# A change to a kernel

A Trainium2 kernel in raw Bass. Each change is traced through the code before it is run; then its result is given, and at the end why.

## The inputs

From the reference program:

~~~python
D_MODEL = 2048
BATCH = 1
SEQ = 256
DEPTH = 2
CHUNK = 64
N_META = 16
Q_BLOCK = 128
N_MIXERS = 2
RMS_EPS = 1e-6
DA_HEADS = 8
DA_HEAD_DIM = D_MODEL // (2 * DA_HEADS)
DA_V_DIM = 2 * DA_HEAD_DIM
ROPE_THETA = 500000.0
ROPE_DIM = DA_HEAD_DIM // 4
POOL_WINDOWS = (2, 4, 8, 16)
POOL_GROUPS = len(POOL_WINDOWS)
POOL_GROUP_DIM = D_MODEL // POOL_GROUPS
N_ATTN_LAYERS = (DEPTH + 1) // 2
N_POOL_LAYERS = DEPTH // 2
DEPTH_2 = 1
PLE_DIM = 256
NORM_EPS = 1e-6
RW_HEADS = 16
RW_HEAD_DIM = 64
RW_WIDTH = RW_HEADS * RW_HEAD_DIM
RW_DECAY_LORA = 64
RW_A_LORA = 64
RW_GATE_LORA = 160
RW_GN_EPS = 64e-5
RW_COLS = 3 * RW_WIDTH + RW_DECAY_LORA + RW_A_LORA + RW_GATE_LORA
RW_SPLITS = (RW_WIDTH, 2 * RW_WIDTH, 3 * RW_WIDTH, 3 * RW_WIDTH + RW_DECAY_LORA, 3 * RW_WIDTH + RW_DECAY_LORA + RW_A_LORA)
MLA_HEADS = 8
MLA_Q_RANK = 512
MLA_KV_RANK = 512
MLA_NOPE = 128
MLA_ROPE = 64
MLA_V = 128
MLA_COLS = MLA_Q_RANK + MLA_KV_RANK + MLA_ROPE
ROPE_BASE = 10000.0
D_FF = 5632
def setup_inputs(seed=0):
    out = dict(first_inputs(seed))
    for name, value in second_inputs(seed + 1).items():
        if name != "x":
            out[name + "_2"] = value
    return out
def setup_inputs(seed=0):
    import zlib
    import numpy as np
    out = dict(_drawn_inputs(seed))
    spreads = {}
    factors = {'pre_mix_norm_2': 2.904,
     'rw_w2_2': 8.0,
     'rw_k_k_2': 7.636,
     'rw_lnx_w_2': 35.959,
     'rw_lnx_b_2': 36.711,
     'mla_q_norm_2': 8.0,
     'mla_kv_norm_2': 8.0,
     'post_mix_norm_2': 5.35,
     'pre_ffn_norm_2': 4.68,
     'conv_b_2': 4.758,
     'post_ffn_norm_2': 22.845,
     'ple_norm_2': 30.396}
    for name, (base, spread) in spreads.items():
        noise = np.random.default_rng([zlib.crc32(name.encode()), seed]).standard_normal(out[name].shape)
        drawn = base * np.exp(spread * noise) if base else spread * noise
        out[name] = __import__('jax').numpy.asarray(drawn.astype(out[name].dtype))
    for name, factor in factors.items():
        out[name] = (out[name] * factor).astype(out[name].dtype)
    return out
~~~

## The kernel

This version passes the check below. Parts that the changes do not touch are left out, as marked.

~~~python
from contextlib import ExitStack
import math
import numpy as np
import concourse.bass as bass
from concourse import mybir
F32 = mybir.dt.float32
F32R = mybir.dt.float32r
I32 = mybir.dt.int32
ALU = mybir.AluOpType
ACT = mybir.ActivationFunctionType
AX = mybir.AxisListType
P = 128
D = 2048
META = 16
SEQ = 256
ROWS = META + SEQ
# ... lines 17 to 19 left out
RAW = 4
BOTH = slice(META, ROWS)
HEADS = 8
HEAD_V = 256
LAM_INIT = 0.8 - 0.6 * math.exp(-0.3 * 0)
EPS = 1e-6
POOL_WINDOWS = (2, 4, 8, 16)
RW_WIDTH = 1024
RW_N = 64
# ... lines 29 to 32 left out
MLA_SCALE = 192 ** -0.5
# ... lines 34 to 39 left out
FIRST_SLOT, N_SLOTS = {}, 0
for _name, _count in SLOTS_OF:
    FIRST_SLOT[_name] = N_SLOTS
# ... lines 43 to 53 left out
CONSTS_OF = [("ident", 128), ("ones", 128), ("head_ones", 128)]
CONSTS_FIRST = [("rope_cos", ROWS), ("rope_sin", ROWS)]
# ... lines 56 to 63 left out
def stage_consts():
# ... lines 65 to 72 left out
    base = fill(CONSTS_OF, {"ident": np.eye(P), "ones": np.ones((P, P)), "head_ones": head})
# ... lines 74 to 91 left out
        self.engine, self.sem, self.n, self.turn, self.per = engine, sem, 0, None, 0
    def did(self, instruction):
        instruction.then_inc(self.sem, 1)
        self.n += 1
        self.settle()
# ... lines 97 to 104 left out
class Chip:
    def __init__(self, nc, ctx):
# ... lines 107 to 111 left out
        self.xa = [self.sb(ctx, f"xa_{x}", [P, KT, ROWS], F32R) for x in ("hi", "lo")]
# ... lines 113 to 115 left out
        self.consts = self.sb(ctx, "consts", [P, columns(CONSTS_OF)[1]])
        self.small = self.sb(ctx, "small", [P, 64])
        self.ps = ctx.enter_context(nc.psum_tensor("banks", [P, 8, 512], F32))
        self.raw_full = [self.sem(f"raw_full{i}") for i in range(RAW)]
    def sb(self, ctx, name, shape, dt=F32):
        return ctx.enter_context(self.nc.sbuf_tensor(name + "_sb", shape, dt))
    def sem(self, name):
        if name not in self.names:
            self.names[name] = self.ctx.enter_context(self.nc.semaphore(name))
        return self.names[name]
    def const(self, name):
        a, b = columns(CONSTS_OF)[0][name]
        return self.consts[:, a:b]
    def param(self, name, k, rows=P):
        return self.params[0:rows, PARAM[name] + k:PARAM[name] + k + 1]
def wide(table, n):
    return table.unsqueeze(1).to_broadcast([P, n, table.shape[1]])
HALVES = (slice(0, 2), slice(2, 4))
def hi_part(c, act, n, x):
    act.copy(c.w_hi[n % RAW][:, HALVES[x]], c.raw[n % RAW][:, HALVES[x]]).then_inc(c.sem("hi_done"), 1)
def split_hi(c, act, n, i=None, step=0):
# ... lines 137 to 142 stand in the diff
    dve.tensor_tensor(c.w_lo[n % RAW][:, half], c.raw[n % RAW][:, half], c.w_hi[n % RAW][:, half].bitcast(F32),
                      ALU.subtract).then_inc(c.sem("lo_done"), 1)
def split_lo(c, dve, n, i=None, step=0):
    for x in range(2):
        lo_part(c, dve, n, x, i, step)
def products(c, pe, n, x, tiles, outs, cols, first, last, i=None, step=0, ready=None, each=False, before=None, halves=(0, 1), used=True, single=None):
    w_hi, w_lo = c.w_hi[n % RAW], c.w_lo[n % RAW]
    x_hi, x_lo = x
    for half in halves:
# ... lines 152 to 178 left out
def banks(c, half, length):
    return [(j, c.ps[:, 4 * half + j, 0:length]) for j in range(4)]
def load_weights(c, sp, wall, h_aside):
    def loads(first, last):
        turns = (last - first) // RAW
        with sp.Fori(0, turns) as i:
            for s in range(RAW):
                sp.wait_ge(c.sem("slot_used"), i * RAW + (first + s - RAW + 1))
                sp.dma_start(c.raw[s][:], wall[i * RAW + (first + s)]).then_inc(c.raw_full[s], 16)
        for n in range(first + turns * RAW, last):
            sp.wait_ge(c.sem("slot_used"), n - RAW + 1)
            sp.dma_start(c.raw[n % RAW][:], wall[n]).then_inc(c.raw_full[n % RAW], 16)
# ... lines 191 to 219 left out
def kept_take(c, dve, t, g):
# ... lines 221 to 223 left out
    dve.tensor_tensor(c.h[:, g, 0:SEQ], c.ps[:, 6 + g % 2, 0:SEQ], t["rs"][:, BOTH], ALU.mult).then_inc(c.sem("gate_kept"), 1)
# ... lines 225 to 230 left out
def root(c, act, bank, out, cols, ready, value, done, width=D, eps="eps", at=0):
    act.wait_ge(ready, value)
    act.activation(out[:, cols], c.ps[:, bank, at:at + cols.stop - cols.start], ACT.Sqrt,
                   bias=c.eps[eps], scale=1.0 / width).then_inc(done, 1)
# ... lines 235 to 254 left out
def begin_act(c, act, cols, g_pre):
    def operand(kg):
        act.wait_ge(c.sem(f"h_in{kg}"), 16)
        for q in range(2 * kg, 2 * kg + 2):
            for k in range(2 * q, 2 * q + 2):
                act.activation(c.xa[0][:, k, cols], c.h[:, k, cols], ACT.Copy, scale=c.param(g_pre, k)).then_inc(c.sem("x_hi_ready"), 1)
    def squares(kg):
# ... lines 262 to 264 left out
    act.wait_ge(c.raw_full[0], 16)
# ... lines 266 to 272 left out
    squares(1)
    operand(2)
    squares(2)
    operand(3)
    split_hi(c, act, 2)
    squares(3)
    split_hi(c, act, 3)
PAIRS = KT // 2
def x_before(b):
# ... lines 282 to 288 stand in the diff
        if gained is not None:
            dve.wait_ge(c.sem("y_gained"), gained + 2 * q + 2)
        dve.tensor_tensor(yq, yq, wide(t["rs"][:, cols], 2), ALU.mult).then_inc(c.sem("y_scaled"), 1)
# ... lines 292 to 298 stand in the diff
        dve.wait_ge(c.sem("x_hi_ready"), KT * b + k + 1)
        if g_pre is None:
            m = dve.tensor_tensor(c.xa[1][:, k, cols], c.h[:, k, cols], c.xa[0][:, k, cols].bitcast(F32), ALU.subtract)
        else:
            m = dve.scalar_tensor_tensor(out=c.xa[1][:, k, cols], in0=c.h[:, k, cols], scalar=c.param(g_pre, k),
                                         in1=c.xa[0][:, k, cols].bitcast(F32), op0=ALU.mult, op1=ALU.subtract)
# ... lines 305 to 310 left out
    def low(q):
        if g_pre is None:
            pair = slice(2 * q, 2 * q + 2)
            dve.wait_ge(c.sem("x_hi_ready"), KT * b + 2 * q + 2)
            dve.tensor_tensor(c.xa[1][:, pair, cols], c.h[:, pair, cols], c.xa[0][:, pair, cols].bitcast(F32),
                              ALU.subtract).then_inc(c.sem("x_ready"), 1)
        else:
            low_one(2 * q, None)
# ... lines 319 to 324 stand in the diff
    updated_one(1, "h_ready")
    scaled(1)
    low_one(1, "x_ready")
    updated(1)
    for q in range(1, PAIRS):
# ... lines 330 to 333 left out
        if q in between:
            between[q]()
    low(PAIRS - 1)
def h_squares_dve(c, dve, st, b, cols):
# ... lines 338 to 340 left out
        st.did(dve.tensor_tensor(four(0), four(0), four(g), ALU.add))
    m = dve.tensor_tensor(c.y[:, 0:2, cols], c.y[:, 0:2, cols], c.y[:, 2:4, cols], ALU.add)
    if b:
# ... lines 344 to 350 stand in the diff
                act.wait_ge(c.sem("h_one"), b)
            else:
                act.wait_ge(c.sem("h_ready"), PAIRS * (b - 1) + q + 1)
            if g_pre is None:
                m = act.copy(c.xa[0][:, k, cols], c.h[:, k, cols])
            else:
                m = act.activation(c.xa[0][:, k, cols], c.h[:, k, cols], ACT.Copy, scale=c.param(g_pre, k))
            m.then_inc(c.sem("x_hi_ready"), 1)
        if g_pre is not None:
            act.activation(c.y[:, 2 * q:2 * q + 2, cols], c.h[:, 2 * q:2 * q + 2, cols], ACT.Square).then_inc(c.sem("h_squared"), 1)
        if q in between:
            between[q]()
# ... lines 363 to 367 left out
def h_sums_pe(c, pe, cols, squares):
    pe.wait_ge(c.sem("squares_ready"), squares)
    for bank, a, part in spare(cols):
        m = pe.matmul(c.ps[:, bank, a:a + part.stop - part.start], c.const("ones"), c.y[:, 0, part], start=True, stop=True)
    m.then_inc(c.sem("stats_done"), 1)
def pre_root_act(c, act, t, norm, cols):
    act.wait_ge(c.sem("stats_done"), norm + 1)
    for bank, a, part in spare(cols):
        m = act.activation(t["sd"][:, part], c.ps[:, bank, a:a + part.stop - part.start], ACT.Sqrt, bias=c.eps["eps"], scale=1.0 / D)
    m.then_inc(c.sem("root_done"), 1)
def pre_root_dve(c, dve, st, t, norm, cols):
    dve.wait_ge(c.sem("root_done"), norm + 1)
    st.did(dve.reciprocal(t["rs"][:, cols], t["sd"][:, cols]))
def keep_busy(c, pe, count, operand, bank):
# ... lines 382 to 389 stand in the diff
            h_sums_pe(c, pe, cols, squares)
# ... lines 391 to 397 stand in the diff
        pe.matmul(c.ps[:, bank, a:a + cols.stop - cols.start], c.const("ones"), t["acc"][:, j, cols], start=j == 0, stop=False)
def y_sums_end_pe(c, pe, t, base, cols, bank, a):
    for j in range(4):
        pe.wait_ge(c.sem("y_squared"), Y_SQUARED * (base // 4) + 3 + j + 1)
        m = pe.matmul(c.ps[:, bank, a:a + cols.stop - cols.start], c.const("ones"), t["sq"][:, j, cols], start=False, stop=j == 3)
    m.then_inc(c.sem("stats_done"), 1)
def y_stage_pe(c, pe, t, n0, x, cols, base, wait_x=None, ready=None, second=None, chunks=range(4)):
    for chunk in chunks:
        if chunk == 1 and second:
            second()
        if chunk >= 2:
            pe.wait_ge(c.sem("y_taken"), base + chunk - 1)
        for s in range(4):
            if chunk == 0 and wait_x:
# ... lines 412 to 423 stand in the diff
def sqrt_table(c, act):
    act.activation(c.small[:, 5:6], c.small[:, 4:5], ACT.Sqrt)
def y_take_act(c, act, chunk, done, cols, base, t, g_post):
    n, half = cols.stop - cols.start, 4 * (chunk % 2)
    bank = lambda j: c.ps[:, half + j, 0:n]
    if chunk == 2:
        act.wait_ge(c.sem("y_added"), Y_ADDED * (base // 4) + 1)
    if chunk < 3:
        act.wait_ge(c.sem("slot_used"), done)
        act.activation((t["sq"] if chunk else t["acc"])[:, :, cols], c.ps[:, half:half + 4, 0:n], ACT.Square).then_inc(c.sem("y_squared"), 1)
        for j in range(4):
            m = gained(c, act, chunk, j, cols, g_post, bank(j))
        m.then_inc(c.sem("y_taken"), 1)
        return
    sqrt_table(c, act)
    act.wait_ge(c.sem("y_added"), Y_ADDED * (base // 4) + 2)
    for j in range(4):
        if j < 3:
            act.wait_ge(c.sem("tile_done"), 3 * (base // 4) + j + 1)
        else:
            act.wait_ge(c.sem("slot_used"), done)
# ... lines 445 to 453 stand in the diff
    count = Y_ADDED * (base // 4)
    dve.wait_ge(c.sem("y_squared"), Y_SQUARED * (base // 4) + chunk + 1)
    dve.tensor_tensor(t["acc"][:, :, cols], t["acc"][:, :, cols], t["sq"][:, :, cols], ALU.add).then_inc(c.sem("y_added"), 1)
    dve.wait_ge(c.sem("y_added"), count + chunk)
    if chunk == 2:
        dve.tensor_tensor(t["acc"][:, 0:2, cols], t["acc"][:, 0:2, cols], t["acc"][:, 2:4, cols], ALU.add).then_inc(c.sem("y_added"), 1)
        if base == 12:
            return
        dve.wait_ge(c.sem("y_added"), count + 3)
        dve.tensor_tensor(t["acc"][:, 0, cols], t["acc"][:, 0, cols], t["acc"][:, 1, cols], ALU.add).then_inc(c.sem("y_added"), 1)
def y_stage_split(c, split, take, n0, begun=2, first=4):
# ... lines 465 to 477 left out
SCALE = 128 ** -0.5
def begin_load(c, t, sp, a):
    def slot(n):
        sp.dma_start(c.raw[n][:], a["weights"][n]).then_inc(c.raw_full[n], 16)
    def part(kg):
# ... lines 483 to 492 left out
    sp.dma_start(c.consts[:], a["consts"]).then_inc(c.sem("consts_in"), 16)
    sp.dma_start(t["first"][:], a["consts_first"]).then_inc(c.sem("consts_in"), 16)
    slot(3)
def attn_pe(c, t, pe):
    ps, S = c.ps, c.sem
# ... lines 498 to 515 left out
    def begin_sums():
# ... lines 517 to 520 left out
        m.then_inc(S("stats_done"), 1)
        pe.wait_ge(S("lam_steps"), 1)
        pe.matmul(ps[:, 4, 0:2], c.const("ones"), t["lam"][:, 0:2], start=True, stop=True).then_inc(S("lam_steps"), 1)
# ... lines 524 to 570 left out
                m = pe.matmul(ps[:, 5 if cur else 7, 0:ROWS], c.const("ones"), t["osq"][:, j, :], start=j == 0, stop=j == tiles - 1)
# ... lines 572 to 604 left out
def attn_act(c, t, act):
    ps, S = c.ps, c.sem
    begin_act(c, act, slice(0, ROWS), "pre0")
    def head(h, i, proj, cur, old):
# ... lines 609 to 622 left out
        if cur:
# ... lines 624 to 629 left out
            for comp in range(2):
                if comp and proj:
                    sp(6)
                for q, a, b, keys in BLOCKS:
                    s = SCORES_AT[q]
                    m = act.activation(t["p"][a:b, comp, q, 0:keys], ps[a:b, 4 + comp, s:s + keys], ACT.Exp,
                                       bias=t["st"][a:b, 6 + 3 * comp + q:7 + 3 * comp + q], scale=SCALE,
# ... lines 637 to 649 left out
        if old:
            w("osum_done", h - 1)
            act.activation(t["so"][:], ps[:, 5 if cur else 7, 0:ROWS], ACT.Sqrt, bias=c.eps["eps"],
                           scale=1.0 / HEAD_V).then_inc(S("oroot_done"), 1)
# ... lines 654 to 676 left out
    S = c.sem
# ... lines 678 to 683 left out
def attn_dve(c, t, dve, st):
    ps, S = c.ps, c.sem
    R = slice(0, ROWS)
# ... lines 687 to 706 left out
    def head(h, i, proj, cur, old):
# ... lines 708 to 710 left out
        if proj:
# ... lines 712 to 715 left out
            if h == 0:
                dve.wait_ge(S("root_done"), 1)
# ... lines 718 to 723 left out
            dve.tensor_tensor(t["qk"][:], ps[:, 0:4, 0:ROWS], wide(t["rs"][:], 4), ALU.mult).then_inc(S("keys_taken"), 1)
# ... lines 725 to 734 left out
                m = dve.tensor_reduce(t["st"][a:b, q:q + 4:3], ps[a:b, 4:6, s:s + keys], AX.X, ALU.max)
            st.did(m)
            dve.tensor_scalar(t["st"][:, 6:12], t["st"][:, 0:6], -SCALE, None, ALU.mult).then_inc(S("negmax_ready"), 1)
# ... lines 738 to 755 left out
            st.did(dve.tensor_scalar(t["st"][:, 21:24], t["st"][:, 21:24], t["lam"][:, 4:5], None, ALU.mult))
# ... lines 757 to 771 left out
            dve.tensor_tensor(c.y[:, bass.ds(at(2 * h, i, 2), 2), :], ps[:, 2:4, 0:ROWS], wide(t["rs"][:], 2),
                              ALU.mult).then_inc(S("g_ready"), 1)
# ... lines 774 to 809 left out
def mid_pe(c, t, pe):
    S = c.sem
    R = slice(0, ROWS)
    n0 = FIRST_SLOT["attn_out"]
    pe.wait_ge(S("z_lo_ready"), HEADS)
    t4 = lambda s: [(k, 4 * s + k) for k in range(4)]
    products(c, pe, n0 + 5, c.xb, t4(3), banks(c, 0, ROWS), R, False, True)
    products(c, pe, n0 + 6, c.xb, t4(2), banks(c, 1, ROWS), R, False, False)
# ... lines 818 to 824 stand in the diff
            products(c, pe, n + s, c.xa, [(k, 4 * s + k) for k in range(4)], banks(c, half, cols.stop - cols.start), cols,
                     s == 0, s == 3, i, 8)
    for g in range(2, 4):
        chunk(n0 + 4 * g, g - 2, g - 1, slice(POOL_FROM[g], ROWS))
# ... lines 829 to 831 left out
    for g in range(4):
        pe.wait_ge(S("pool_in_taken" if g < 2 else "pooled_done"), 7 + g if g < 2 else g - 1)
        pe.wait_ge(S("mixed_ready"), g + 1)
        products(c, pe, FIRST_SLOT["pool_group"] + g, c.xb, [(k, 4 * g + k) for k in range(4)],
                 banks(c, g % 2, SEQ), BOTH, True, True)
    n0 = FIRST_SLOT["pool_out"]
    pe.wait_ge(S("pooled_done"), 3)
    y_stage_pe(c, pe, t, n0, c.xa, BOTH, 4, lambda s: pe.wait_ge(S("pooled_ready"), s + 1))
MIXED_AT = {8: 0, 11: 1, 15: 2, 20: 3}
POOL_FROM = [ROWS - SEQ - width for width in POOL_WINDOWS]
def mid_act(c, t, act):
    S = c.sem
# ... lines 844 to 852 stand in the diff
        act.copy(c.xb[0][:, 4 * g:4 * g + 4, BOTH], t["mixed"][:, :, BOTH]).then_inc(S("mixed_hi"), 1)
    for m in range(4, 34):
        split_hi(c, act, n0 + m)
        if m == 6:
            pre_root_act(c, act, t, 2, R)
# ... lines 858 to 868 left out
    for g in range(4):
        split_hi(c, act, n0 + 34 + g)
        act.wait_ge(S("pooled_done"), g + 1)
# ... lines 872 to 880 stand in the diff
    for g, width in enumerate(POOL_WINDOWS):
        u = t["u"][g % 2]
        pool.wait_ge(S("pool_in_taken"), g + 1)
        if g == 1:
            pool.dma_start(t["positions"], a["positions"].partition_broadcast(P)).then_inc(S("late_in"), 16)
        src, flip, f = u, 0, POOL_FROM[g]
        for n in range(g + 1):
# ... lines 888 to 890 left out
            src, flip = dst, 1 - flip
# ... lines 892 to 896 left out
def mid_dve(c, t, dve, st):
    S, ps = c.sem, c.ps
    R = slice(0, ROWS)
    n0 = FIRST_SLOT["attn_out"]
    y_stage_split(c, lambda n: split_lo(c, dve, n), lambda chunk, n: y_add_dve(c, dve, chunk, R, 0, t), n0, 5, 6)
    boundary_dve(c, dve, st, t, 1, 1, R, "pre1", {2: lambda: split_lo(c, dve, n0 + 18), 4: lambda: split_lo(c, dve, n0 + 19)})
    n0 = FIRST_SLOT["pool_in"]
# ... lines 904 to 920 left out
            dve.tensor_tensor(out, ps[:, 4 * (chunk % 2):4 * (chunk % 2) + 4, 0:cols.stop - cols.start], wide(t["rs"][:, cols], 4),
                              ALU.mult).then_inc(S("pool_in_taken"), 1)
# ... lines 923 to 945 left out
    n0 = FIRST_SLOT["pool_out"]
# ... lines 947 to 960 left out
    for part in parts:
        st.did(dve.scalar_tensor_tensor(out=x[:], in0=turns[:], scalar=-part, in1=x[:], op0=ALU.mult, op1=ALU.add))
# ... lines 963 to 967 left out
    st.did(dve.scalar_tensor_tensor(out=x[:], in0=x[:], scalar=math.pi / 2, in1=t["turn"][:], op0=ALU.add, op1=ALU.subtract))
    dve.tensor_scalar(x[:], x[:], pi, -pi, ALU.min, ALU.max).then_inc(c.sem("angles_ready"), 1)
def shifted(c, dve, st, t, half, tiles, mu, mu_at, out, taken, first=None, behind=None):
# ... lines 971 to 973 left out
    dve.tensor_tensor(z[:, 0:tiles, 1:257], c.ps[:, 4 * half:4 * half + tiles, 0:SEQ], wide(t["rs"][:, BOTH], tiles),
                      ALU.mult).then_inc(c.sem(taken), 1)
# ... lines 976 to 999 left out
def norm_back(c, pe, t, src, count):
    pe.wait_ge(c.sem("norm_inverted"), count)
    for j in (0, 2, 1, 3):
        rows, unit_ = slice(64 * (j // 2), 64 * (j // 2) + 64), 64 * (j // 2) + 2 * (j % 2)
        for p in range(2):
            spread = c.const("ident")[rows, unit_ + p:unit_ + p + 1].to_broadcast([64, 64])
            m = pe.matmul(c.ps[64 * p:64 * p + 64, 2 + j // 2, 256 * (j % 2):256 * (j % 2) + 256], spread, src[rows, 0, :],
                          start=True, stop=True)
# ... lines 1008 to 1014 stand in the diff
    def head_sums(src, bank, done):
        for j in range(4):
            m = pe.matmul(ps[:, bank + j // 2, 256 * (j % 2):256 * (j % 2) + 256], ones, src[:, j, :], start=True, stop=True)
        m.then_inc(S(done), 1)
    for b in range(2):
# ... lines 1020 to 1117 left out
        for src, base in ((t["bt"], 0), (t["kt"], 2), (t["v"], 4)):
            for j in range(4):
                for cc in range(2):
                    out = ps[:, base + j // 2, 128 * (2 * (j % 2) + cc):128 * (2 * (j % 2) + cc) + 128]
                    part = src[:, j, 128 * cc:128 * cc + 128]
# ... lines 1123 to 1172 left out
def rw_act(c, t, act):
    ps, S = c.ps, c.sem
    n = FIRST_SLOT["rw_down"]
    half = lambda x: ps[:, x:x + 2, :].rearrange("p b (j r) -> p (b j) r", j=2)
# ... lines 1177 to 1191 left out
    for b in range(2):
# ... lines 1193 to 1199 left out
        for bank, out, name in ((0, t["w"], "w0"), (2, t["a"], "a0")):
            for j in range(4):
                m = act.activation(out[:, j, :], ps[:, bank + j // 2, 256 * (j % 2):256 * (j % 2) + 256], ACT.Sigmoid,
                                   bias=c.param(name, 4 * b + j))
# ... lines 1204 to 1218 left out
        for j in range(4):
            m = act.activation(t["r"][:, j, :], t["a"][:, j, :], ACT.Identity, scale=c.param("k_a", 4 * b + j),
                               bias=c.small[:, 8 + 4 * b + j:9 + 4 * b + j])
# ... lines 1222 to 1234 left out
        act.copy(t["bon"][:], half(2)).then_inc(S("bonus_taken"), 1)
        split_hi(c, act, n + 15)
        split_hi(c, act, n + 16)
        for level in range(1, 6):
            for g in range(2):
                v = 2 * (5 * b + level - 1) + g + 1
                act.wait_ge(S("tm_done"), v)
                act.copy(t["tt"][:, 8 * g:8 * g + 8, :], ps[:, g, :].rearrange("p (u i) -> p u i", u=8)).then_inc(S("t_ready"), 1)
# ... lines 1243 to 1248 left out
        for i, (dst, base) in enumerate(((t["nb"], 0), (t["nk"], 2), (t["nv"], 4))):
            act.wait_ge(S("turned_rw"), 3 * b + i + 1)
            act.copy(dst[:].rearrange("p (q u) i -> p q u i", q=2),
                     ps[:, base:base + 2, :].rearrange("p b (m q i) -> p q (b m) i", m=4, q=2)).then_inc(S("turned_taken"), 1)
        act.wait_ge(S("lv_done"), b + 1)
        act.copy(t["la"][:], ps[:, 0:2, :].rearrange("p b (u i) -> p (b u) i", u=8)).then_inc(S("lv_taken"), 1)
        split_hi(c, act, n + 20)
        for x in range(CHUNKS):
            q, v = slice(64 * (x % 2), 64 * (x % 2) + 64), CHUNKS * b + x + 1
            act.wait_ge(S("sa_done"), v)
            act.copy(t["sa"][q], ps[q, 0, :].rearrange("p (u i) -> p u i", u=8)).then_inc(S("sa_taken"), 1)
            act.wait_ge(S("yt_done"), v)
            act.copy(t["yt"][:, :, 64 * x:64 * x + 64], ps[:, 3, 0:256].rearrange("p (j i) -> p j i", j=4)).then_inc(S("yt_copied"), 1)
# ... lines 1262 to 1264 left out
        act.activation(t["sq"][:], t["yt"][:], ACT.Square).then_inc(S("centred_squared"), 1)
def rw_root(c, t, act, b):
    act.wait_ge(c.sem("vars_done"), b + 1)
    act.activation(t["sq"][:, 0, :], c.ps[:, 2, 0:SEQ], ACT.Sqrt, bias=c.eps["rw"],
                   scale=1.0 / RW_N).then_inc(c.sem("vars_rooted"), 1)
def rw_pool(c, t, pool, st, a):
    S = c.sem
    pool.wait_ge(S("stats_done"), 5)
# ... lines 1273 to 1290 left out
def rw_dve(c, t, dve, st):
    ps, S = c.ps, c.sem
# ... lines 1293 to 1295 left out
    half = lambda x: ps[:, x:x + 2, :].rearrange("p b (j r) -> p (b j) r", j=2)
# ... lines 1297 to 1300 left out
    dve.wait_ge(S("root_done"), 5)
# ... lines 1302 to 1318 left out
    for b in range(2):
# ... lines 1320 to 1337 left out
        dve.reciprocal(t["bon"][:, 0, :], t["bon"][:, 0, :]).then_inc(S("norm_inverted"), 1)
        split_lo(c, dve, n + 8)
        split_lo(c, dve, n + 9)
        dve.wait_ge(S("key_factor"), b + 1)
        st.did(dve.tensor_tensor(t["k"][:], t["k"][:], t["r"][:], ALU.mult))
        split_lo(c, dve, n + 10)
# ... lines 1344 to 1350 stand in the diff
                                         in1=t["k"][:, j, :], op0=ALU.mult, op1=ALU.mult)
        m.then_inc(S("bonus_in"), 1)
        dve.wait_ge(S("exps_ready"), b + 1)
# ... lines 1354 to 1410 left out
        def y_added(x):
# ... lines 1412 to 1444 left out
                lo_part(c, dve, n + 21, 1)
def rw_finish(c, t, dve, st, b, split):
    dve.wait_ge(c.sem("vars_rooted"), b + 1)
# ... lines 1448 to 1454 stand in the diff
                              c.param("lnx_b", 4 * b + j), ALU.mult, ALU.add)
    m.then_inc(c.sem("rw_normed"), 1)
# ... lines 1457 to 1463 left out
def mla_pe(c, t, rw, pe):
    ps, S = c.ps, c.sem
# ... lines 1466 to 1471 left out
            m = pe.matmul(low_bank(x), c.const("ones"), t["sq4"][:, j, :], start=j == 0, stop=j == tiles - 1)
# ... lines 1473 to 1506 left out
    def scores(h):
        e, bank = h % 2, h % 2
        rows = slice(64 * e, 64 * e + 64)
# ... lines 1510 to 1514 left out
    def turned(h):
        bank = 2 + h % 2
# ... lines 1517 to 1519 left out
        pe.transpose(ps[:, bank, 2 * P:3 * P], t["pm"][:, h % 2, 1, P:2 * P], c.const("ident")).then_inc(S("mla_turned"), 1)
# ... lines 1521 to 1544 left out
def mla_act(c, t, rw, act):
    ps, S = c.ps, c.sem
    n = FIRST_SLOT["mla_in"]
    def low_root(x):
        act.wait_ge(S("low_summed"), x + 1)
        act.activation(t["low_rs"][:, x, :], ps[:, 4 - 4 * x, SEQ:2 * SEQ], ACT.Sqrt, bias=c.eps["eps"], scale=1.0 / 512).then_inc(S("low_rooted"), 1)
    for m in range(2, 10):
# ... lines 1552 to 1554 left out
        if m == 6:
            act.wait_ge(S("rw_out"), 2)
            act.copy(c.xb[0][:, 0:8, BOTH], c.y[:, 0:8, 0:SEQ]).then_inc(S("rw_hi"), 1)
        if m in (5, 9):
# ... lines 1559 to 1563 left out
            for j in range(4):
                m_ = act.activation(c.xb[0][:, 8 + 4 * x + j, BOTH], t["low"][:, 4 * x + j, :], ACT.Copy,
                                    scale=c.param(("q_norm", "kv_norm")[x], j))
# ... lines 1567 to 1589 left out
    def exps(h):
# ... lines 1591 to 1593 left out
        for i, (b, a, z, keys) in enumerate(MLA_BLOCKS):
            m = act.activation(t["pm"][a:z, h % 2, b, 0:keys], ps[a:z, h % 2, SEQ * b:SEQ * b + keys], ACT.Exp,
                               bias=t["ms"][a:z, h % 2, 2 + b:3 + b], scale=MLA_SCALE, accum_out=t["ms"][a:z, h % 2, 4 + b:5 + b])
# ... lines 1597 to 1620 left out
    ps, S = c.ps, c.sem
# ... lines 1622 to 1660 left out
        half = 4 * ((x + 1) % 2)
# ... lines 1662 to 1718 left out
def mix_pe(c, t, pe):
    S = c.sem
# ... lines 1721 to 1742 left out
    y_stage_pe(c, pe, t, n, c.xa, BOTH, 8, lambda s: pe.wait_ge(S("mix_ready"), s + 1))
MIX_TAKES = {5: 0, 9: 1, 11: 2, 13: 3}
def mix_act(c, t, act):
    S = c.sem
    n = FIRST_SLOT["mix"]
    def operand(kg):
        ks = slice(4 * kg, 4 * kg + 4)
        act.wait_ge(S("mixed"), kg + 1)
        act.copy(c.xa[0][:, ks, BOTH], c.y[:, ks, 0:SEQ]).then_inc(S("mix_hi"), 1)
# ... lines 1752 to 1770 left out
                x = MIX_TAKES[m]
                act.wait_ge(S("mix_taken"), 4 * k - 4 + x + 1)
                act.activation(t["gates"][x][:], t["gates"][x][:], ACT.Sigmoid).then_inc(S("mix_gate"), 1)
# ... lines 1774 to 1782 stand in the diff
    def operand(kg):
        ks = slice(4 * kg, 4 * kg + 4)
        dve.wait_ge(S("mix_hi"), kg + 1)
        dve.tensor_tensor(c.xa[1][:, ks, BOTH], c.y[:, ks, 0:SEQ], c.xa[0][:, ks, BOTH].bitcast(F32),
                          ALU.subtract).then_inc(S("mix_ready"), 1)
    def gated(number, gate, done, signals):
        dve.wait_ge(S("slot_used"), done)
        dve.wait_ge(S("mix_gate"), signals)
        dve.tensor_tensor(gate, ps[:, 4 * (number % 2):4 * (number % 2) + 4, 0:SEQ], gate, ALU.mult).then_inc(S("mix_taken"), 1)
# ... lines 1792 to 1815 left out
                    dve.tensor_tensor(gates[x], ps[:, 4 * (x % 2):4 * (x % 2) + 4, 0:SEQ], wide(t["rs"][:, BOTH], 4),
                                      ALU.mult).then_inc(S("mix_taken"), 1)
# ... lines 1818 to 1824 left out
    dve.wait_ge(S("h_moved"), 32)
    boundary_dve(c, dve, st, t, 3, 5, BOTH, "pre_ffn", {2: lambda: split_lo(c, dve, n + 18), 4: lambda: split_lo(c, dve, n + 19)})
def ffn_pe(c, t, pe):
# ... lines 1828 to 1834 stand in the diff
        for x in range(2):
            if x == 0:
                pe.wait_ge(S("up_out_taken"), i * 2 + 1)
# ... lines 1838 to 1850 left out
    def ple(half):
# ... lines 1852 to 1854 left out
        for chunk in range(2):
            if half == 0:
                pe.wait_ge(S("down_taken"), 4 * (FF_STEPS - 1) + 1 + chunk)
            elif chunk:
                pe.wait_ge(S("y_taken"), 16)
# ... lines 1860 to 1871 left out
    for x in range(4):
        pe.wait_ge(S("e_taken" if x < 2 else "y_taken"), x + 1 if x < 2 else 12 + x - 1)
        down(n, x, c.xa, BOTH, each=x == 3)
# ... lines 1875 to 1878 left out
    def gate(slot, chunk, s, which=None):
# ... lines 1880 to 1896 left out
        for half in range(2):
# ... lines 1898 to 1917 left out
    pe.wait_ge(S("root_done"), 8)
# ... lines 1919 to 1970 left out
def ffn_act(c, t, act):
    S = c.sem
    n = FIRST_SLOT["ffn"]
    def scaled(x, f, i):
# ... lines 1975 to 1977 left out
        for j in range(4):
            tile = 44 * x + 4 * f + j
            m = act.activation(t["conv"][x][:, j, :], t["up"][x][:, j, 2:], ACT.Identity,
                               bias=conv_param(c, 3, tile, i), scale=conv_param(c, 2, tile, i))
# ... lines 1982 to 1985 left out
    def hi(f, i):
        act.wait_ge(S("ff_f"), at(f + 1, i, 1))
        act.copy(c.xf[0][:], t["ff"][:]).then_inc(S("ff_hi"), 1)
# ... lines 1989 to 1996 left out
    act.copy(t["ple_hi"][:], t["ple"][:]).then_inc(S("ple_steps"), 1)
# ... lines 1998 to 2012 left out
    act.copy(c.xa[0][:, 0:4, BOTH], t["ff"][:]).then_inc(S("ff_hi"), 1)
    n = FIRST_SLOT["ffn_last"]
    def e_taken(x):
# ... lines 2016 to 2019 left out
        act.copy(by_rows(t["e"][:])[:, :, of_chunk(x)], c.ps[:, E_BANK[x]:E_BANK[x] + 2, :]).then_inc(S("e_taken"), 1)
    def taken(x):
        if x == 2:
            act.wait_ge(S("y_added"), Y_ADDED * 3 + 1)
        act.wait_ge(S("y_taken"), 12 + x + 1)
        y = c.y[:, 4 * x:4 * x + 4, BOTH]
        act.activation((t["sq"] if x else t["acc"])[:, :, BOTH], y, ACT.Square).then_inc(S("y_squared"), 1)
    def with_gain(x):
        act.wait_ge(S("y_squared"), Y_SQUARED * 3 + (x + 1 if x < 3 else 7))
        for j in range(4):
            gained(c, act, x, j, BOTH, "post_ffn", c.y[:, 4 * x + j, BOTH]).then_inc(S("y_gained"), 1)
# ... lines 2031 to 2038 left out
    gate = FIRST_SLOT["ple_gate"]
    split_hi(c, act, gate)
    act.wait_ge(c.raw_full[(gate + 1) % RAW], 16 * ((gate + 1) // RAW + 1))
    hi_part(c, act, gate + 1, 0)
    sqrt_table(c, act)
    act.wait_ge(S("y_added"), Y_ADDED * 3 + 2)
    for j in range(4):
        if j < 3:
            act.wait_ge(S("tile_added"), j + 1)
        else:
            act.wait_ge(S("y_taken"), 16)
        act.activation(t["sq"][:, j, BOTH], c.y[:, 12 + j, BOTH], ACT.Square).then_inc(S("y_squared"), 1)
    with_gain(2)
# ... lines 2052 to 2058 stand in the diff
    def gated(x, tiles):
        act.activation(y[:, tiles, of_chunk(x)], c.ps[:, GATE_BANK[x] + tiles.start:GATE_BANK[x] + tiles.stop, :],
                       ACT.Sigmoid).then_inc(S("ple_gated"), 1)
    def gated_part(z):
        act.activation(y[:, 1, last_part(z)], c.ps[:, LAST_BANK[z], 0:SEQ], ACT.Sigmoid).then_inc(S("ple_gated"), 1)
    def squared(x, tile, cols=None):
        aside = (t["acc"], t["sq"], t["tmp"], t["ff"])[x][:].rearrange("p k r -> p (k r)")[:, of_chunk(tile)]
        if cols is None:
            cols = of_chunk(x)
        act.activation(aside[:, 0:cols.stop - cols.start], y[:, tile, cols], ACT.Square,
                       accum_out=row_sums(c, x, tile)).then_inc(S("y_squared"), 1)
    def rooted(tile):
        act.wait_ge(S("squares_ready"), 5 + tile)
        act.activation(row_norm(c, "root", tile), row_norm(c, "sum", tile), ACT.Sqrt, bias=c.eps["eps"],
                       scale=1.0 / D).then_inc(S("root_done"), 1)
    for m in range(4, 16):
        split_hi(c, act, n + m)
        if m - 1 in GATE_DONE:
# ... lines 2077 to 2079 left out
            act.wait_ge(S("y_taken"), 16 + x + 1)
# ... lines 2081 to 2085 left out
    act.wait_ge(S("y_taken"), 20)
# ... lines 2087 to 2091 left out
    act.wait_ge(S("y_taken"), 21)
# ... lines 2093 to 2097 left out
    for z, (tile, x) in enumerate(BY_DIAGONAL):
        act.wait_ge(S("turned"), HEADS + 8 + z + 1)
        act.copy(y[:, tile, of_chunk(x)], c.ps[:, H_BANK[4 * tile + x], :]).then_inc(S("e_taken"), 1)
def ffn_pool(c, t, pool, st, a):
    S = c.sem
    pool.wait_ge(S("stats_done"), 7)
# ... lines 2104 to 2111 left out
def ffn_dve(c, t, dve, st):
    S, ps = c.sem, c.ps
    n = FIRST_SLOT["ffn"]
    out = lambda x: ps[:, 4 * (x % 2):4 * (x % 2) + 4, 0:SEQ]
    def taken(x, f, i, done):
        dve.wait_ge(S("slot_used"), done)
        dve.tensor_tensor(t["up"][x][:, :, 2:], out(x), wide(t["rs"][:, BOTH], 4), ALU.mult).then_inc(S("up_out_taken"), 1)
# ... lines 2119 to 2155 left out
    with dve.Fori(0, FF_STEPS - 1) as i:
        st.enter(i, 2)
        base = n + 8
        def added(x):
            dve.wait_ge(S("slot_used"), at(base + 9 + x, i, 12))
# ... lines 2161 to 2187 left out
        dve.tensor_tensor(y, y, out(x), ALU.add).then_inc(S("y_taken"), 1)
        split_lo(c, dve, n + 2 + x)
        y_add_dve(c, dve, x, BOTH, 12, t)
    for j in range(4):
# ... lines 2192 to 2196 left out
        dve.tensor_tensor(y, y, ps[:, 4 + j, 0:SEQ], ALU.add).then_inc(S("tile_added" if j < 3 else "y_taken"), 1)
# ... lines 2198 to 2203 left out
    def gated(tiles, cols):
        dve.tensor_tensor(y[:, tiles, cols], y[:, tiles, cols], e[:, tiles, cols], ALU.mult).then_inc(S("y_taken"), 1)
# ... lines 2206 to 2209 left out
    def squared_last():
        part = y[:, 1, last_part(1)]
        st.did(dve.scalar_tensor_tensor(out=t["ff"][:, 3, 0:SEQ], in0=part, scalar=1.0, in1=part, op0=ALU.mult, op1=ALU.mult,
                                        accum_out=row_sums(c, 4, 1)))
    def summed(tile):
        dve.wait_ge(S("y_squared"), Y_SQUARED * 4 + 7 + tile)
        dve.tensor_reduce(row_norm(c, "sum", tile), c.small[:, 24 + 4 * tile:28 + 5 * tile], AX.X, ALU.add).then_inc(S("squares_ready"), 1)
    def reciprocal(tile):
        dve.wait_ge(S("root_done"), 9 + tile)
        st.did(dve.reciprocal(row_norm(c, "rs", tile), row_norm(c, "root", tile)))
    def row_out(tile, x):
        dve.wait_ge(S("turned"), HEADS + 4 * tile + x + 1)
        dve.scalar_tensor_tensor(out=y[:, tile, of_chunk(x)], in0=e[:, tile, of_chunk(x)], scalar=row_norm(c, "rs", tile),
                                 in1=ps[:, H_BANK[4 * tile + x], :], op0=ALU.mult, op1=ALU.add).then_inc(S("h_ready"), 1)
    for m in range(4, 16):
        split_lo(c, dve, n + m)
        if m - 1 in GATE_DONE:
# ... lines 2227 to 2231 left out
            dve.wait_ge(S("y_taken"), 16 + x + 1)
# ... lines 2233 to 2235 left out
    dve.wait_ge(S("y_taken"), 20)
# ... lines 2237 to 2244 left out
    dve.wait_ge(S("y_taken"), 21)
# ... lines 2246 to 2249 left out
    dve.wait_ge(S("y_taken"), 22)
# ... lines 2251 to 2254 left out
    dve.tensor_scalar(diagonal(t), c.const("ident"), row_norm(c, "rs", 1), None, ALU.mult).then_inc(S("squares_ready"), 1)
# ... lines 2256 to 2260 left out
        cols = slice(SLOT_N * a, SLOT_N * a + 2 * SLOT_N)
# ... lines 2262 to 2266 left out
def program(nc, a):
    with ExitStack() as ctx:
        c = Chip(nc, ctx)
        c.turns, c.kept = {}, 0
        c.eps = {"eps": c.small[:, 0:1], "rw": c.small[:, 1:2]}
# ... lines 2272 to 2274 left out
        consts = c.sb(ctx, "consts_first", [P, columns(CONSTS_FIRST)[1]])
# ... lines 2276 to 2299 left out
        with ExitStack() as second:
            lasting = place(second, [("kpe", [P, SEQ]), ("rs_2", [P, ROWS]), ("sd_2", [P, ROWS])]) | rope
            lasting["rs"], lasting["sd"] = lasting["rs_2"], lasting["sd_2"]
# ... lines 2303 to 2305 left out
            units = lambda x: x.rearrange("p (u i) -> p u i", i=RW_N)
            with ExitStack() as scope:
                m = t["rw"] = place(scope, [
# ... lines 2309 to 2314 stand in the diff
                flat = [m[f"rw_tile{n}"][:] for n in range(11)]
                for n, name in enumerate(("bt", "kt", "v", "bon", "g", "r", "k", "a", "w", "cs", "kk")):
                    m[name] = tiles(flat[n])
# ... lines 2318 to 2320 left out
                m["yt"], m["sq"] = m["bt"], m["kt"]
# ... lines 2322 to 2352 left out
        S = c.sem
# ... lines 2354 to 2382 left out
            st = Steps(dve, S("dve_step"))
# ... lines 2384 to 2401 left out
def slots(w, cols=SLOT_N):
# ... lines 2403 to 2405 left out
def pack_weights(x):
# ... lines 2407 to 2409 left out
        for part in parts:
# ... lines 2411 to 2417 left out
    pool_in = slots(x["pool_w_in"][0])
# ... lines 2419 to 2422 left out
    rw, mla, gate = w[:, :3360], w[:, 3360:4448], w[:, 4448:]
# ... lines 2424 to 2467 left out
    for half, part in enumerate(e.transpose(2, 1, 0, 3, 4).reshape(2, P, 4, SLOT_N)):
        out[FIRST_SLOT[f"ple{half}"]] = part
    gate = slots(x["w_ple_gate_2"][0])
# ... lines 2471 to 2498 left out
def kernel(**inputs):
# ... lines 2500 to 2502 left out
    base, first, rw = stage_consts()
    rows = np.concatenate([x["meta_tokens"], x["x"][0]], 0)
# ... lines 2505 to 2519 left out
~~~

## The check

Each version is built for the chip and then run in the instruction-level simulator with its race detector on. The run must end, and the outputs must be finite and agree with the reference within bounds. A version can fail by a data race, a semaphore race, a deadlock, NaN or inf, wrong values, a read of memory that it has not written, or a refusal by the build. The simulator fills memory that was never written with NaN and refuses most reads of bytes that still belong to an earlier tile.

## Change 1, to the kernel above

~~~diff
--- before.py
+++ after.py
@@ -137,6 +137,10 @@
     act.wait_ge(c.raw_full[n % RAW], at(16 * (n // RAW + 1), i, 16 * (step // RAW)))
     for x in range(2):
         hi_part(c, act, n, x)
+def split_hi_part(c, act, n, x):
+    if x == 0:
+        act.wait_ge(c.raw_full[n % RAW], 16 * (n // RAW + 1))
+    hi_part(c, act, n, x)
 def lo_part(c, dve, n, x, i=None, step=0):
     half = HALVES[x]
     dve.wait_ge(c.sem("hi_done"), at(2 * n + x + 1, i, 2 * step))
@@ -282,7 +286,13 @@
     return PAIRS * b
 def boundary_dve(c, dve, st, t, b, norm, cols, g_pre, between, gained=None):
     dve.wait_ge(c.sem("root_done"), norm + 1)
-    st.did(dve.reciprocal(t["rs"][:, cols], t["sd"][:, cols]))
+    if gained is not None:
+        st.did(dve.reciprocal(t["rs"][:, cols], t["sd"][:, cols]))
+    else:
+        part = (cols.stop - cols.start) // 4
+        dve.reciprocal(t["sd"][:, 0:part], t["sd"][:, 0:part]).then_inc(c.sem("y_added"), 1)
+        dve.wait_ge(c.sem("norm_spread"), SPREAD_AT[b])
+    by_group = lambda x: x.rearrange("p (g r) -> p g r", g=4)
     done = PAIRS * (b - 1)
     def scaled(q):
         yq = c.y[:, 2 * q:2 * q + 2, cols]
@@ -292,7 +302,9 @@
     def scaled_one(k):
         if gained is not None:
             dve.wait_ge(c.sem("y_gained"), gained + k + 1)
-        return dve.tensor_tensor(c.y[:, k, cols], c.y[:, k, cols], t["rs"][:, cols], ALU.mult)
+        if k or gained is not None:
+            return dve.tensor_tensor(c.y[:, k, cols], c.y[:, k, cols], t["rs"][:, cols], ALU.mult)
+        return dve.tensor_tensor(by_group(c.y[:, k, cols]), by_group(c.y[:, k, cols]), c.ps[:, 0:4, 0:part], ALU.mult)
     def updated_one(k, done_by):
         dve.tensor_tensor(c.h[:, k, cols], c.h[:, k, cols], c.y[:, k, cols], ALU.add).then_inc(c.sem(done_by), 1)
     def low_one(k, done_by):
@@ -319,6 +331,8 @@
             low_one(2 * q + 1, "x_ready")
     st.did(scaled_one(0))
     updated_one(0, "h_one")
+    if gained is None:
+        dve.wait_ge(c.sem("root_done"), norm + 2)
     scaled_one(1).then_inc(c.sem("y_scaled"), 1)
     low_one(0, "x_one")
     dve.wait_ge(c.sem("y_scaled"), done + 1)
@@ -344,7 +358,10 @@
         st.did(m)
         m = dve.tensor_tensor(c.y[:, 0, cols], c.y[:, 0, cols], c.y[:, 1, cols], ALU.add)
     m.then_inc(c.sem("squares_ready"), 1)
-def boundary_act(c, act, b, cols, g_pre, between):
+def boundary_act(c, act, t, b, cols, g_pre, between):
+    if g_pre is not None:
+        act.wait_ge(c.sem("norm_spread"), SPREAD_AT[b])
+        act.copy(t["rs"][:, cols].rearrange("p (g r) -> p g r", g=4), c.ps[:, 0:4, 0:(cols.stop - cols.start) // 4]).then_inc(c.sem("root_done"), 1)
     for q in range(PAIRS):
         for k in range(2 * q, 2 * q + 2):
             if k == 0:
@@ -382,8 +399,10 @@
     for _ in range(count):
         pe.matmul(c.ps[:, bank, 0:2 * P], operand[:, 0:P], operand[:, 0:2 * P], start=True, stop=True)
 FIRST_TWO = [0, 4, 1, 2, 3, 5, 6, 7]
-def first_two_pe(c, pe, n0, x, b, cols, squares, chunks):
-    keep_busy(c, pe, 8, c.consts, 1)
+def first_two_pe(c, pe, t_y, n0, x, b, cols, squares, chunks):
+    keep_busy(c, pe, 1, c.consts, 1)
+    y_spread_pe(c, pe, t_y, b, cols)
+    keep_busy(c, pe, 3, c.consts, 5)
     for slot, m in enumerate(FIRST_TWO):
         half, s = m // 4, m % 4
         if m == 5:
@@ -391,7 +410,32 @@
         outs, part = chunks[half]
         products(c, pe, n0 + slot, x, [(k, 4 * s + k) for k in range(4)], outs, part, s == 0, s == 3,
                  ready=None if half else x_before(b) + 2 * s, single=b if m == 0 else None)
-Y_SQUARED, Y_ADDED = 7, 4
+Y_SQUARED, Y_ADDED = 7, 5
+SPREAD_AT = {1: 1, 2: 2, 3: 7}
+def y_rows_pe(c, pe, t, base, cols):
+    part = (cols.stop - cols.start) // 4
+    for j in range(-1, 4):
+        if j < 0:
+            pe.wait_ge(c.sem("y_added"), Y_ADDED * (base // 4) + 4)
+        else:
+            pe.wait_ge(c.sem("y_squared"), Y_SQUARED * (base // 4) + 3 + j + 1)
+        src = t["acc"][:, 0, :] if j < 0 else t["sq"][:, j, :]
+        for g in range(4):
+            m = pe.matmul(c.ps[32 * g:32 * g + 32, 0, 0:part], c.const("ones")[:, 0:32], src[:, cols.start + part * g:cols.start + part * g + part],
+                          start=j < 0, stop=j == 3)
+    m.then_inc(c.sem("stats_done"), 1)
+def y_spread_pe(c, pe, t, b, cols):
+    part = (cols.stop - cols.start) // 4
+    pe.wait_ge(c.sem("y_added"), Y_ADDED * b)
+    for g in range(4):
+        rows = slice(32 * g, 32 * g + 32)
+        m = pe.matmul(c.ps[:, g, 0:part], c.const("ident")[rows, 32 * g:32 * g + 1].to_broadcast([32, P]),
+                      t["sd"][rows, 0:part], start=True, stop=True)
+    m.then_inc(c.sem("norm_spread"), 1)
+def y_root(c, act, t, cols, norm):
+    part = (cols.stop - cols.start) // 4
+    act.wait_ge(c.sem("stats_done"), norm + 1)
+    act.activation(t["sd"][:, 0:part], c.ps[:, 0, 0:part], ACT.Sqrt, bias=c.eps["eps"], scale=1.0 / D).then_inc(c.sem("root_done"), 1)
 def y_sums_begin_pe(c, pe, t, base, cols, bank, a):
     pe.wait_ge(c.sem("y_added"), Y_ADDED * (base // 4) + (3 if base == 12 else 4))
     for j in range(2 if base == 12 else 1):
@@ -412,12 +456,11 @@
                 wait_x(s)
             if chunk == s == 3:
                 pe.wait_ge(c.sem("y_taken"), base + 3)
-                y_sums_begin_pe(c, pe, t, base, cols, 0, 0)
             products(c, pe, n0 + 4 * chunk + s, x, [(k, 4 * s + k) for k in range(4)],
                      banks(c, chunk % 2, cols.stop - cols.start), cols, s == 0, s == 3,
                      ready=None if ready is None or chunk else ready + 2 * s, each=chunk == s == 3,
                      single=ready // PAIRS if ready is not None and chunk == s == 0 else None)
-    y_sums_end_pe(c, pe, t, base, cols, 0, 0)
+    y_rows_pe(c, pe, t, base, cols)
 def gained(c, act, chunk, j, cols, g_post, src):
     k = 4 * chunk + j
     return act.activation(c.y[:, k, cols], src, ACT.Copy, scale=c.param(g_post, k))
@@ -445,9 +488,9 @@
         act.activation(t["sq"][:, j, cols], bank(j), ACT.Square).then_inc(c.sem("y_squared"), 1)
         if j < 2:
             gained(c, act, chunk, j, cols, g_post, bank(j))
-    for j in range(2, 4):
-        m = gained(c, act, chunk, j, cols, g_post, bank(j))
-    m.then_inc(c.sem("y_taken"), 1)
+    gained(c, act, chunk, 2, cols, g_post, bank(2))
+    y_root(c, act, t, cols, base // 2 + 1)
+    gained(c, act, chunk, 3, cols, g_post, bank(3)).then_inc(c.sem("y_taken"), 1)
 def y_add_dve(c, dve, chunk, cols, base, t):
     if chunk not in (1, 2):
         return
@@ -818,7 +861,7 @@
     products(c, pe, n0 + 7, c.xb, t4(3), banks(c, 1, ROWS), R, False, True)
     y_stage_pe(c, pe, t, n0, c.xb, R, 0, chunks=(2, 3))
     n0 = FIRST_SLOT["pool_in"]
-    first_two_pe(c, pe, n0, c.xa, 1, R, 2, [(banks(c, g, ROWS - POOL_FROM[g]), slice(POOL_FROM[g], ROWS)) for g in range(2)])
+    first_two_pe(c, pe, t, n0, c.xa, 1, R, 2, [(banks(c, g, ROWS - POOL_FROM[g]), slice(POOL_FROM[g], ROWS)) for g in range(2)])
     def chunk(n, half, free, cols, i=None):
         pe.wait_ge(S("pool_in_taken"), at(free, i, 2))
         for s in range(4):
@@ -844,9 +887,7 @@
     R = slice(0, ROWS)
     n0 = FIRST_SLOT["attn_out"]
     y_stage_split(c, lambda n: split_hi(c, act, n), lambda chunk, n: y_take_act(c, act, chunk, n, R, 0, t, "post0"), n0, 5, 6)
-    root(c, act, 0, t["sd"], R, S("stats_done"), 2, S("root_done"))
-    split_hi(c, act, n0 + 18)
-    boundary_act(c, act, 1, R, "pre1", {1: lambda: split_hi(c, act, FIRST_SLOT["pool_in"] + 3)})
+    boundary_act(c, act, t, 1, R, "pre1", {q: lambda q=q: split_hi_part(c, act, FIRST_SLOT["pool_in"] + 2 + q // 2, q % 2) for q in range(4)})
     n0 = FIRST_SLOT["pool_in"]
     def mixed(g):
         act.wait_ge(S("mixed_done"), g + 1)
@@ -872,9 +913,7 @@
         act.copy(c.xa[0][:, 4 * g:4 * g + 4, BOTH], t["tmp"][:, :, BOTH]).then_inc(S("pooled_hi"), 1)
     n0 = FIRST_SLOT["pool_out"]
     y_stage_split(c, lambda n: split_hi(c, act, n), lambda chunk, n: y_take_act(c, act, chunk, n, BOTH, 4, t, "post1"), n0)
-    root(c, act, 0, t["sd"], BOTH, S("stats_done"), 4, S("root_done"))
-    split_hi(c, act, n0 + 18)
-    boundary_act(c, act, 2, BOTH, "pre_mix", {1: lambda: split_hi(c, act, FIRST_SLOT["rw_down"] + 3)})
+    boundary_act(c, act, t, 2, BOTH, "pre_mix", {q: lambda q=q: split_hi_part(c, act, FIRST_SLOT["rw_down"] + 2 + q // 2, q % 2) for q in range(4)})
 def mid_pool(c, t, pool, st, a):
     S = c.sem
     R = slice(0, ROWS)
@@ -1008,7 +1047,7 @@
     m.then_inc(c.sem("norm_spread"), 1)
 def rw_pe(c, t, pe):
     ps, S = c.ps, c.sem
-    first_two_pe(c, pe, FIRST_SLOT["rw_down"], c.xa, 2, BOTH, 3, [(banks(c, 0, SEQ)[:3], BOTH), (banks(c, 1, SEQ), BOTH)])
+    first_two_pe(c, pe, t["of_mid"], FIRST_SLOT["rw_down"], c.xa, 2, BOTH, 3, [(banks(c, 0, SEQ)[:3], BOTH), (banks(c, 1, SEQ), BOTH)])
     t4 = lambda s: [(k, 4 * s + k) for k in range(4)]
     ones = c.const("head_ones")
     at_, cuts = [slice(0, 64), slice(64, 128)], [slice(64 * x, 64 * x + 64) for x in range(CHUNKS)]
@@ -1344,7 +1383,7 @@
         dve.wait_ge(S("slot_used"), n + 9)
         shifted(c, dve, st, t, 1, 4, "mu_rkv", 4 * b, t["r"], "rw_taken", lambda: split_lo(c, dve, n + 11))
         split_lo(c, dve, n + 12)
-        dve.wait_ge(S("norm_spread"), 2 * b + 1)
+        dve.wait_ge(S("norm_spread"), 2 * b + 3)
         st.did(dve.tensor_tensor(t["kk"][:], t["kk"][:], half(2), ALU.mult))
         for j in range(4):
             m = dve.scalar_tensor_tensor(out=t["bon"][:, j, :], in0=t["r"][:, j, :], scalar=c.param("r_k", 4 * b + j),
@@ -1448,7 +1487,7 @@
     dve.reciprocal(t["sq"][:, 0, :], t["sq"][:, 0, :]).then_inc(c.sem("norm_inverted"), 1)
     split(3)
     split(4)
-    dve.wait_ge(c.sem("norm_spread"), 2 * b + 2)
+    dve.wait_ge(c.sem("norm_spread"), 2 * b + 4)
     st.did(dve.tensor_tensor(t["yt"][:], t["yt"][:], c.ps[:, 2:4, :].rearrange("p b (j r) -> p (b j) r", j=2), ALU.mult))
     for j in range(4):
         m = dve.tensor_scalar(t["yt"][:, j, :], t["yt"][:, j, :], c.param("lnx_w", 4 * b + j),
@@ -1774,9 +1813,7 @@
     n = FIRST_SLOT["mix_out"]
     operand(3)
     y_stage_split(c, lambda n: split_hi(c, act, n), lambda chunk, n: y_take_act(c, act, chunk, n, BOTH, 8, t, "post_mix"), n)
-    root(c, act, 0, t["sd"], BOTH, S("stats_done"), 6, S("root_done"))
-    split_hi(c, act, n + 18)
-    boundary_act(c, act, 3, BOTH, "pre_ffn", {1: lambda: split_hi(c, act, FIRST_SLOT["ffn"] + 3)})
+    boundary_act(c, act, t, 3, BOTH, "pre_ffn", {q: lambda q=q: split_hi_part(c, act, FIRST_SLOT["ffn"] + 2 + q // 2, q % 2) for q in range(4)})
 def mix_dve(c, t, dve, st):
     S, ps = c.sem, c.ps
     n = FIRST_SLOT["mix"]
@@ -1828,7 +1865,7 @@
     S = c.sem
     n = FIRST_SLOT["ffn"]
     t4 = lambda s: [(k, 4 * s + k) for k in range(4)]
-    first_two_pe(c, pe, n, c.xa, 3, BOTH, 4, [(banks(c, half, SEQ), BOTH) for half in range(2)])
+    first_two_pe(c, pe, t, n, c.xa, 3, BOTH, 4, [(banks(c, half, SEQ), BOTH) for half in range(2)])
     def down(n, x, operand, cols, i=None, each=False):
         products(c, pe, n + x, operand, [(k, k) for k in range(4)], banks(c, x % 2, SEQ), cols, True, True, i, 12, each=each)
     with pe.Fori(0, FF_STEPS - 1) as i:
@@ -2052,7 +2089,7 @@
     root(c, act, 4, t["sd"], BOTH, S("stats_done"), 8, S("root_done"), at=SEQ)
     with_gain(3)
     e_taken(2)
-    boundary_act(c, act, 4, BOTH, None, {0: lambda: hi_part(c, act, gate + 1, 1), 1: lambda: split_hi(c, act, gate + 2),
+    boundary_act(c, act, t, 4, BOTH, None, {0: lambda: hi_part(c, act, gate + 1, 1), 1: lambda: split_hi(c, act, gate + 2),
                                          3: lambda: e_taken(3), 4: lambda: split_hi(c, act, gate + 3)})
     n = FIRST_SLOT["ple_gate"]
     y = by_rows(c.y[:])
@@ -2309,6 +2346,7 @@
                     ("masks", [P, columns(CONSTS_RW)[1]]), ("lora_hi", [P, 3, SEQ], F32R), ("lora_lo", [P, 3, SEQ], F32R),
                     ("ar_flat", [P, 4 * 4 * 2 * RW_N]), ("pb", [P, 8, RW_N]), ("sa", [P, 8, RW_N]), ("state", [P, 4, RW_N])] + [(f"rw_tile{n}", [P, 4 * SEQ]) for n in range(11)])
                 m.update(lasting)
+                m["of_mid"] = t["mid"]
                 m["ends"] = m["sd"][:, SEQ:SEQ + 16].rearrange("p (j x) -> p j x", j=4)
                 m["ar"] = m["ar_flat"].rearrange("p (j x s) -> p j x s", j=4, x=CHUNKS)
                 m["lora"] = m["ar_flat"][:, 0:3 * SEQ].rearrange("p (j r) -> p j r", j=3)
~~~

### Trace

1. The hunks, in order.
   - `split_hi_part`: one half of a slot's hi split, waiting on `raw_full` when x is 0.
   - `boundary_dve`: for `gained is None`, reciprocal of `sd[:, 0:part]` in place, `y_added` +1, wait `norm_spread`; tile 0 is scaled from PSUM banks 0-3; wait `root_done` at `norm + 2`.
   - `boundary_act`: copies banks 0-3 to `t["rs"]`, `root_done` +1.
   - `first_two_pe`: a shorter `keep_busy`, and `y_spread_pe`.
   - `Y_ADDED` 4 to 5; `SPREAD_AT`; new `y_rows_pe`, `y_spread_pe`, `y_root`.
   - `y_stage_pe`: the sums go to `y_rows_pe`. `y_take_act`: `y_root` before the last gain.
   - Three callers lose `root(...)` and `split_hi(n0 + 18)` and pass new `between` tables.
   - `norm_spread` waits in rw become 2b+3 and 2b+4; `of_mid` names the mid scope; the b=4 caller passes `t`.

2. Is the new row layout legal? `cols` is 272 or 256 wide, so `part` is 68 or 64. `y_rows_pe` writes `c.ps[32 * g:32 * g + 32, 0, 0:part]`, so g = 0..3 land on partitions 0, 32, 64, 96, each with K=128 and M=32. Each g opens its own group in bank 0 with `start=j < 0`. The Trainium skill's PSUM page says a start clears bits per bank and 32-partition quadrant, so the four groups do not clear one another. All 128 partitions of `sd[:, 0:part]` are then written by `y_root`. This closes.

3. Is bank 0 free for `y_rows_pe`? Chunk 2 used banks 0-3. At chunk 3, s 3, PE keeps `pe.wait_ge(c.sem("y_taken"), base + 3)`, which covers chunk 2's take. Chunk 3 uses banks 4-7. Closed by that wait.

4. Does `Y_ADDED = 5` count right? For base 0, `y_add_dve` increments at chunk 1 (1), chunk 2 (2), the pair add (3) and the last add (4); the boundary reciprocal makes 5. `y_rows_pe` waits 5·(base//4)+4 and `y_spread_pe` waits 5b: 5, 10, 15. Base 12 starts at 15 and its waits are 16, 17, 18. The count agrees.

5. Does `norm_spread` count right? Boundary 1 makes 1 and boundary 2 makes 2. The rw waits are then 2b+3 and 2b+4: 3, 4, 5, 6. Boundary 3 makes 7, and `SPREAD_AT[3]` is 7. The count agrees.

6. `y_spread_pe` operands: `ident` rows 32g..32g+31, column 32g broadcast to [32, P], against `sd[rows, 0:part]`. Within the 32 rows only row 32g is 1, so all 128 output partitions get that row of group g. Row tiles 0, 32, 64, 96 write banks 0, 1, 2, 3, one each, so different row tiles do not share a bank. The values are right provided `sd` is.

7. Now `root_done`. Formerly each norm made one increment: the start 1, post0's `root` 2, `pre_root_act(..., 2, R)` 3, post1's `root` 4, then 5, 6, 7, and 8 from the `root` waiting on `stats_done` 8. The unchanged waits fit: `dve.wait_ge(S("root_done"), 5)` in `rw_dve`, 8 in `ffn_pe`, `9 + tile` at the end. After the change, each of boundaries 1-3 has two increments: `y_root` replaces `root`, and the `rs` copy in `boundary_act` also does `.then_inc(c.sem("root_done"), 1)`.

8. New sequence: start 1, `y_root` of post0 2, copy of boundary 1 3, `pre_root_act` of norm 2 4, `y_root` of post1 5, copy of boundary 2 6. At boundary 1 the DVE waits 2 and then 3, as intended. `pre_root_dve` waits `norm + 1` = 3 if called with norm 2; the copy has already met it. Could something else order that reciprocal behind the square root? Its call is in left-out lines, and a later `split_lo` before it could wait on hi parts issued after `pre_root_act`. This place stays open.

9. Boundary 2 is printed: `boundary_dve` for norm 3 begins `dve.wait_ge(c.sem("root_done"), norm + 1)`, that is 4. The fourth increment is `pre_root_act` of norm 2, long before post1's sums; post1's `y_root` is the fifth. So the wait passes early. The next DVE instruction is `dve.reciprocal(t["sd"][:, 0:part], t["sd"][:, 0:part])`, a read and write of columns 0..63. ACT's `y_root` writes those same columns after `stats_done` 4.

10. Is there another edge? `y_root` waits for PE, which waits `y_added` 9 and the four `y_squared`. DVE makes `y_added` 9 in `y_add_dve`, before the reciprocal; that puts `y_root` after DVE's last add, not on either side of the reciprocal. From ACT to DVE, `hi_done` could help only through a hi part issued after `y_root`. The old `split_hi(c, act, n0 + 18)` there was removed; the slots passed to `boundary_act` run inside its loop, behind a wait on `norm_spread`. Any hi part that the DVE needs before the boundary must be issued before the boundary, and `y_root` is followed in `y_take_act` only by the last gain. The body of `y_stage_split` is left out, but no printed edge closes this.

11. The effect spreads. The early reciprocal makes `y_added` 10. PE finishes issuing `y_rows_pe`, then `y_spread_pe` waits only `y_added` 10, so it reads `sd` and overwrites bank 0 while `y_root` reads bank 0 and writes `sd`. PE has no wait there on ACT's root.

12. A further place, met earlier. In boundary 1, after `norm_spread` 1, ACT copies `c.ps[:, 0:4, 0:68]` while DVE's `scaled_one(0)` reads the same `c.ps[:, 0:4, 0:part]`. Both wait only for `norm_spread`. The DVE's wait at `norm + 2` comes after its PSUM read, and ACT's copy precedes its `h_one` wait. The Trainium skill's PSUM page counts two engines on one bank and quadrant as a collision, reads against reads included. Whether the simulator reports read against read is not shown, but steps 9 to 11 do not depend on it.

13. Could a semaphore race or a hang come first? All printed `root_done` increments are on ACT, `y_added` on DVE, `norm_spread` on PE, and the surplus only releases waits early, so nothing starves. Wrong values or NaN would follow from stale `sd`, but the race is the cause and is met on the way. The forecast is a data race: on `sd` and bank 0 at the second boundary, possibly already the shared banks 0-3 at the first.

Verdict before the run: it fails with a data race (chance of passing: 4 in 100).

### Result

The version failed with a data race.

~~~text
PsumBankConflict: PSUM bank conflict (core 0): Activation READ(banks) and the earlier DVE READ(banks) both use PSUM bank 0, partitions 0-31, and nothing orders them: the earlier instruction is DVE instruction #459 and engine Activation is only synchronized with DVE instructions through #458.
Prior Instruction I-16344 : DVE TensorTensor wait:S[norm_spread]>=1 out=[dt.float32@y_sb_set:[[4352, 128], [1, 272]]] in=[dt.float32@y_sb_set:[[4352, 128], [1, 272]], dt.float32@banks_set:[[4096, 128], [512, 4], [1, 68]]] op=AluOpType.mult  update:S[dve_step]++1
Current Instruction I-14410 : ACT TensorCopy wait:S[norm_spread]>=1 out=[dt.float32@rs_mid_sb_set:[[272, 128], [1, 272]]] in=[dt.float32@banks_set:[[4096, 128], [512, 4], [1, 68]]]  update:S[root_done]++1
~~~

## Trying a fix

Step 12 found this: DVE #459, `scaled_one(0)`, and the ACT copy read bank 0 after only `norm_spread` 1; ACT knows DVE through #458. The copy must follow `h_one`. Steps 7 to 10 found the root count slip, which needs a separate copy signal.

~~~diff
--- before.py
+++ after.py
@@ -333,5 +333,5 @@
     updated_one(0, "h_one")
     if gained is None:
-        dve.wait_ge(c.sem("root_done"), norm + 2)
+        dve.wait_ge(c.sem("rs_copied"), b)
     scaled_one(1).then_inc(c.sem("y_scaled"), 1)
     low_one(0, "x_one")
@@ -362,5 +362,6 @@
     if g_pre is not None:
         act.wait_ge(c.sem("norm_spread"), SPREAD_AT[b])
-        act.copy(t["rs"][:, cols].rearrange("p (g r) -> p g r", g=4), c.ps[:, 0:4, 0:(cols.stop - cols.start) // 4]).then_inc(c.sem("root_done"), 1)
+        act.wait_ge(c.sem("h_one"), b)
+        act.copy(t["rs"][:, cols].rearrange("p (g r) -> p g r", g=4), c.ps[:, 0:4, 0:(cols.stop - cols.start) // 4]).then_inc(c.sem("rs_copied"), 1)
     for q in range(PAIRS):
         for k in range(2 * q, 2 * q + 2):
~~~

`h_one` b follows the DVE's settled PSUM read and precedes its wait for the copy, so the readers are ordered without a cycle. `rs_copied` counts 1, 2, 3, and `root_done` returns to one increment per norm, so post1's reciprocal waits for the fourth. One more semaphore is used; the total is not printed. Left-out consumers of `sd` in the mid scope, and the row-tile matmuls, are the remaining risks. Chance of passing: 82 in 100.

The patched version passed the check.

The run confirms that the patched version meets neither the reported conflict nor another; no run tested the `rs_copied` hunk alone, and the version was not run on a chip. The `h_one` wait cures the fault by a real order. It holds the copy until tile 0's update is done, which is more than DVE's read needs, and gives up the overlap of the copy with both. The printed code shows no other place to mend.

## Why change 1 failed

The deciding rule is that two engines need an order on one bank and quadrant, even read against read. It comes from the Trainium skill's PSUM page, and the message agrees. Before the change DVE made `t["rs"]` itself and scaled from SBUF, so ACT's root was the only reader of bank 0 there.

For the second slip the rule is that a wait for at least a count is met by any increments that reach it. One increment per norm had kept `norm + 1` exact.

A chip can be harmed: the page measures ScalarE-read with VectorE-read as `PSUM_COLLISION`, with mostly wrong data for colliding readers. One event releases both reads here, so overlap is likely (not run).

The trace in hindsight. Step 12 found the reported pair and quoted both waits, but the ending ranked it second. Step 13 is false in "at the second boundary, possibly already the shared banks 0-3 at the first": the first boundary's reads have no order on any schedule, and the run stopped there.

The result settles step 12's doubt: the simulator does report read against read.

The `root_done` fault of steps 7 to 11 recounts correctly, but its race was never run. The patched version lacks it, because the copy now increments `rs_copied`. Steps 8 to 10 rested partly on left-out lines. Step 9's "Boundary 2 is printed" is false: the body of `boundary_dve` is printed in part, but its call for norm 3 is not, and that number follows from the numbering of the other norms. Recounted, the numbers in steps 4 and 5 hold.

To carry over. When a change lets a second engine access a PSUM bank and quadrant that another engine uses, look for an edge between the two accesses: reads of one bank and quadrant by ScalarE and VectorE collide too, and a wait that both share does not order them. Recount later waits whenever an added instruction increments a shared semaphore.
